# A change to a kernel

A Trainium2 kernel in raw Bass. Each change is traced through the code before it is run; then its result is given, and at the end why.

## The inputs

From the reference program:

~~~python
D_MODEL = 1024
BATCH = 1
SEQ = 512
DEPTH = 1
N_MEM = 256
D_MIX = D_MODEL
D_MLSTM = D_MIX // 2
N_MLSTM_HEADS = 4
MLSTM_HEAD_DIM = D_MLSTM // N_MLSTM_HEADS
MLSTM_CHUNK = 128
CONV_WIDTH = 5
D_GMLP = D_MIX - D_MLSTM
N_GMLP_GROUPS = 4
GMLP_GROUP_DIM = D_GMLP // N_GMLP_GROUPS
GMLP_CHUNK = 128
N_GATES = 4 * N_MLSTM_HEADS
PROJ_COLS = 4 * D_MLSTM + N_GATES + 2 * D_GMLP
N_XATTN_HEADS = 4
XATTN_HEAD_DIM = D_MODEL // N_XATTN_HEADS
N_EXPERT_GROUPS = 4
EXPERTS_PER_GROUP = 8
N_EXPERTS = N_EXPERT_GROUPS * EXPERTS_PER_GROUP
TOP_K_IN_GROUP = 2
D_EXPERT = D_MODEL // 2
MOE_BLOCK = 128
RMS_EPS = 1e-6
LN_EPS = 1e-5
NEG_INIT = -1e30
DEPTH_2 = 2
N_BRANCH = 4
BRANCH_WIDTH = 256
HEAD_DIM = 64
N_HEADS = BRANCH_WIDTH // HEAD_DIM
MLA_Q_RANK = 256
MLA_KV_RANK = 128
MLA_NOPE_DIM = 64
MLA_ROPE_DIM = 32
MLA_V_DIM = BRANCH_WIDTH // N_HEADS
ROPE_BASE = 10000.0
CONV_CH = BRANCH_WIDTH
CONV_WIDTH_2 = 31
FORGET_BIAS_INIT = 3.0
Q_BLOCK = 128
N_GROUPS = 4
TOP_K = 2
def setup_inputs(seed=0):
    out = dict(first_inputs(seed))
    for name, value in second_inputs(seed + 1).items():
        if name != "x":
            out[name + "_2"] = value
    return out
def setup_inputs(seed=0):
    import zlib
    import numpy as np
    out = dict(_drawn_inputs(seed))
    spreads = {}
    factors = {'conv_b': 4.621,
     'ln_v_b': 3.822,
     'b_rg': 3.634,
     'b_re': 4.284,
     'b_gate_2': 8.0,
     'b_forget_2': 64.0,
     'mla_q_norm_2': 8.0,
     'mla_kv_norm_2': 8.0,
     'conv_b_2': 5.443,
     'conv_ln_g_2': 8.0,
     'conv_ln_b_2': 7.07,
     'b_router_group_2': 6.294,
     'b_router_expert_2': 5.291}
    for name, (base, spread) in spreads.items():
        noise = np.random.default_rng([zlib.crc32(name.encode()), seed]).standard_normal(out[name].shape)
        drawn = base * np.exp(spread * noise) if base else spread * noise
        out[name] = jnp.asarray(drawn.astype(out[name].dtype))
    for name, factor in factors.items():
        out[name] = (out[name] * factor).astype(out[name].dtype)
    return out
~~~

## The kernel

This version passes the check below. Parts that the changes do not touch are left out, as marked.

~~~python
from contextlib import ExitStack
import numpy as np
import concourse.bass as bass
from concourse import mybir
from concourse.alu_op_type import AluOpType as ALU
P = 128
F32 = mybir.dt.float32
F32R = mybir.dt.float32r
HI, LO = 0, 1
I32 = mybir.dt.int32
U32 = mybir.dt.uint32
ACT = mybir.ActivationFunctionType
AX_X = mybir.AxisListType.X
BIG = 1e30
D = 1024
S = 512
DC = D // P
TT = S // P
# ... lines 19 to 21 left out
SLOTS = 64
# ... lines 23 to 25 left out
class Stage:
# ... lines 27 to 30 left out
    def sb(self, name, shape, dtype=F32, side=None):
        return self.stack.enter_context(self.nc.sbuf_tensor(f"{self.name}_{name}", shape, dtype, side=side))
    def sem(self, name):
        handle = self.nc.alloc_semaphore(f"{self.name}_{name}")
        self.sems.append(handle)
        return handle
# ... lines 37 to 44 left out
        self.engine, self.semaphore, self.count = engine, semaphore, 0
# ... lines 46 to 49 left out
def cols(ap, n):
    return ap.unsqueeze(len(ap.shape)).to_broadcast(list(ap.shape) + [n])
class Item:
    def __init__(self, chunk, operands, rows, n, engine, out):
        self.chunk, self.operands, self.rows, self.n, self.engine, self.out = chunk, operands, rows, n, engine, out
WIDTH = 256
FIRST = 4
def dense(nc, name, k, chunks, items, raw_ring=3, side=None, before=None, act_side=None, pe_side=None, banks=8,
          act_item=None, sp_side=None):
    ps = k["ps"]
    widest = max(c.shape[2] for c in chunks)
    deepest = max(c.shape[1] for c in chunks)
    last_item = {it.chunk: i for i, it in enumerate(items)}
    nth, counts = [], {"act": 0, "dve": 0}
    for it in items:
        counts[it.engine] += 1
# ... lines 66 to 71 stand in the diff
        landed = [st.sem(f"weights_landed{i}") for i in range(raw_ring)]
        first_high_ready = st.sem("first_high_ready")
        first_low_ready = st.sem("first_low_ready")
        high_ready = st.sem("high_ready")
        low_ready = st.sem("low_ready")
        bank_full = st.sem("bank_full")
        emptied = {"act": st.sem("emptied_by_act"), "dve": st.sem("emptied_by_dve")}
        def raw_of(c):
            return raw[:, c % raw_ring, 0:chunks[c].shape[1], 0:chunks[c].shape[2]]
        def part_of(c, part):
            return w[:, c % 2, part, 0:chunks[c].shape[1], 0:chunks[c].shape[2]]
        def wait_low(engine, c):
            if c == 0:
                engine.wait_ge(first_low_ready, first)
            else:
# ... lines 87 to 117 stand in the diff
                    if pe_side is not None:
                        pe_side(pe, i)
# ... lines 120 to 139 stand in the diff
                    if c + 1 < len(chunks):
                        high(c + 1)
                    for i, it in enumerate(items):
                        if it.chunk == c and it.engine == "act":
                            act.wait_ge(bank_full, i + 1)
                            it.out(nc.scalar, ps[0:it.rows, i % banks, 0:it.n]).then_inc(emptied["act"], 1)
                        if it.chunk == c and act_item is not None:
# ... lines 147 to 150 left out
            def _(dve):
                def first_low(n):
                    dve.wait_ge(first_high_ready, n + 1)
                    span = slice(n * step, (n + 1) * step)
                    nc.vector.tensor_tensor(part_of(0, LO)[:, span], raw_of(0)[:, span], part_of(0, HI)[:, span],
                                            ALU.subtract).then_inc(first_low_ready, 1)
                def low(c):
                    dve.wait_ge(high_ready, c)
                    nc.vector.tensor_tensor(part_of(c, LO), raw_of(c), part_of(c, HI), ALU.subtract).then_inc(low_ready, 1)
# ... lines 160 to 167 stand in the diff
                    if c + 1 < len(chunks):
                        low(c + 1)
                    for i, it in enumerate(items):
                        if it.chunk == c and it.engine == "dve":
                            dve.wait_ge(bank_full, i + 1)
                            it.out(nc.vector, ps[0:it.rows, i % banks, 0:it.n]).then_inc(emptied["dve"], 1)
# ... lines 174 to 177 left out
PARTS = ((HI, HI), (HI, LO), (LO, HI))
def by_token(chunk, hT, t, a, b, engine, out, kc=DC):
    return Item(chunk, lambda w: [(hT[:, p, c, t * P:(t + 1) * P], w[:, q, c, a:b]) for c in range(kc) for p, q in PARTS],
                P, b - a, engine, out)
def by_feature(chunk, hT, a, engine, out, n=S, kc=DC):
    return Item(chunk, lambda w: [(w[:, p, c, a:a + P], hT[:, q, c, 0:n]) for c in range(kc) for p, q in PARTS],
                P, n, engine, out)
class TurnSplit:
# ... lines 186 to 202 stand in the diff
        high = self.dst[:, HI, c, :]
        if self.bias is None:
            self.nc.scalar.activation(high, self.bank(c), ACT.Identity, scale=scale).then_inc(self.high_ready, 1)
            return
# ... lines 207 to 211 left out
        self.nc.scalar.activation(high, self.bank(c), ACT.Identity, scale=scale, bias=bias).then_inc(self.high_ready, 1)
        act.wait_ge(self.high_ready, c + 1)
        self.nc.scalar.activation(self.spare[:, c, :], high, ACT.Identity, scale=-1.0, bias=bias).then_inc(self.away_ready, 1)
    def low(self, dve, c):
        vec = self.nc.vector
        low, high = self.dst[:, LO, c, :], self.dst[:, HI, c, :]
        if self.bias is not None and c % 2 == 1:
            dve.wait_ge(self.high_ready, c + 1)
            vec.tensor_tensor(low, self.spare[:, c, :], high, ALU.subtract).then_inc(self.low_ready, 1)
            return
        if self.bias is not None:
            n = c + 1
            dve.wait_ge(self.full, n + 1)
            vec.tensor_scalar(self.spare[:, n, :], self.bank(n), self.factor[:, n:n + 1], self.bias[:, n:n + 1], ALU.mult,
                              ALU.add).then_inc(self.whole_ready, 1)
            dve.wait_ge(self.away_ready, c // 2 + 1)
            vec.scalar_tensor_tensor(low, self.bank(c), self.factor[:, c:c + 1], self.spare[:, c, :], ALU.mult,
                                     ALU.add).then_inc(self.low_ready, 1)
            return
        dve.wait_ge(self.high_ready, c + 1)
        if self.factor is None:
            vec.tensor_tensor(low, self.bank(c), high, ALU.subtract).then_inc(self.low_ready, 1)
        else:
            vec.scalar_tensor_tensor(low, self.bank(c), self.factor[:, c:c + 1], high, ALU.mult,
                                     ALU.subtract).then_inc(self.low_ready, 1)
# ... lines 237 to 245 stand in the diff
                                  scale=self.factor).then_inc(self.high_ready, 1)
    def low(self, dve, c):
        dve.wait_ge(self.high_ready, c + 1)
        self.nc.vector.scalar_tensor_tensor(self.dst[:, LO, c, :], self.src[:, c, :], self.factor,
                                            self.dst[:, HI, c, :], ALU.mult, ALU.subtract).then_inc(self.low_ready, 1)
def turn_split(nc, name, k, tiles, src, dst, n, factor=None):
    turned = TurnSplit(nc, k, tiles, src, dst, n, factor)
# ... lines 253 to 274 left out
def rms_rows(nc, name, parts, eps, loads=()):
    with Stage(nc, name) as st:
        junk = st.sb("junk", [P, max(width for _, _, _, width in parts)])
        ss = [st.sb(f"ss{n}", [P, 4, tiles]) for n, (_, _, tiles, _) in enumerate(parts)]
        squared, mean_ready, root_ready, chain = (st.sem(n) for n in ("squared", "mean_ready", "root_ready", "dve_chain"))
        act_chain, landed = st.sem("act_chain"), st.sem("landed")
        with nc.Block() as block:
            @block.sync
            def _(sp):
                for dst, src in loads:
                    sp.dma_start(dst, src).then_inc(landed, 16)
                if loads:
                    sp.wait_ge(landed, 16 * len(loads))
            @block.scalar
            def _(act):
                link = Chain(act, act_chain)
                for n, (x, h, tiles, width) in enumerate(parts):
                    for t in range(tiles):
# ... lines 293 to 299 left out
            def _(dve):
                link = Chain(dve, chain)
                dve.wait_ge(squared, 1)
                for n, (x, h, tiles, width) in enumerate(parts):
# ... lines 304 to 323 left out
def attention(nc, name, k, kind, units, query, key, value, out, dv, scale, branches=None):
    ps, ident, vec, sca = k["ps"], k["ident"], nc.vector, nc.scalar
    U = len(units)
    late = 1 if kind in ("stick", "mlstm") else 0
    with Stage(nc, name) as st:
# ... lines 329 to 338 left out
        first = st.sem("logits_ready")
# ... lines 340 to 360 left out
        with nc.Block() as block:
# ... lines 362 to 366 left out
            def _(pe):
                for n in range(steps):
                    if n < U:
                        u = units[n]
                        wait(pe, first if kind != "mlstm" and u.mask is not None else w_ready, n - 1)
                        qs, ks = query(u.head, u.tile), key(u.head, u.lo, u.hi)
                        pairs = list(zip(qs, ks)) if isinstance(qs, list) else [(qs, ks)]
# ... lines 374 to 400 left out
            def _(act):
# ... lines 402 to 404 left out
                for n in range(steps):
# ... lines 406 to 408 left out
                    if n < U:
                        u = units[n]
                        c = u.column
                        wait(act, first, n + 1)
# ... lines 413 to 441 left out
            def _(dve):
                link = Chain(dve, chain)
                for n in range(steps):
# ... lines 445 to 447 left out
                    if n < U:
# ... lines 449 to 452 left out
                        if kind == "mlstm":
                            link(vec.tensor_tensor_reduce(buf(lg, n), u.row, u.mask, 1.0, -3e38, ALU.add, ALU.max, mx[:, one]))
                            vec.tensor_scalar(nm[:, one], mx[:, one], -1.0, None, ALU.mult)
                            vec.scalar_tensor_tensor(low[:, 0, one], mx[:, one], -1.0, u.shift, ALU.mult,
                                                     ALU.subtract).then_inc(first, 1)
                        elif kind == "stick":
                            wait(dve, sc_full, n + 1)
                            vec.tensor_tensor(buf(lg, n), scores(n), u.mask, ALU.add).then_inc(first, 1)
                        else:
# ... lines 462 to 471 left out
                            vec.tensor_scalar(nm[:, one], mx[:, one], -scale if kind == "softmax" else -1.0, None,
                                              ALU.mult).then_inc(first, 1)
# ... lines 474 to 516 left out
    for n, shape, dt in (("ident", [P, P], F32), ("ones", [P, P], F32), ("before", [P, P], F32), ("upto", [P, P], F32),
                         ("mask_le", [P, 2 * S - P], F32), ("mask_lt", [P, 2 * S - P], F32),
                         ("iota_e", [P, NE], F32), ("group_of", [P, NE], F32), ("iota", [P, SLOTS], F32), ("choice", [P, 2, TT], F32), ("second", [P, 1], F32)):
# ... lines 520 to 599 left out
class ExpertRing:
    def __init__(self, nc, st, w_gate_up, w_down, ff, early):
        self.st, self.w_gate_up, self.w_down, self.ff = st, w_gate_up, w_down, ff
        self.n = 3 * 512 // ff
        self.gu, self.wd = {}, {}
        self.landed = [[st.sem(f"{m}_landed{s}") for m in ("gate_up", "down")] for s in range(self.n)]
# ... lines 606 to 613 left out
    def load(self, sp, e, s, m):
        if m == 0:
            sp.dma_start(self.gu[s][:].rearrange("p m c f -> p (m c f)"),
                         self.w_gate_up[bass.ds(e, 1)].rearrange("e p m c f -> p (e m c f)")).then_inc(self.landed[s][0], 16)
        else:
            sp.dma_start(self.wd[s][:].rearrange("p c f -> p (c f)"),
                         self.w_down[bass.ds(e, 1)].rearrange("e p c f -> p (e c f)")).then_inc(self.landed[s][1], 16)
# ... lines 621 to 644 left out
def moe(nc, name, k, x, rows_dram, scaled, gain, bias, ring, router, norm, alpha=1.0, finish=None):
# ... lines 646 to 649 left out
    HALF = FF // 2
    HF = HALF // P
    ident, ps = k["ident"], k["ps"]
    y_dram = nc.dram_tensor(f"{name}_dram_y", [4 * S, D // 2], F32).ap()
    spare_dram = nc.dram_tensor(f"{name}_dram_spare", [5, SLOTS], F32).ap()
    with Stage(nc, name) as st:
# ... lines 656 to 679 left out
        pairs = st.sb("pairs", [1, 3, 1])
# ... lines 681 to 733 left out
        with nc.Block() as block:
            @block.sync
            def _(sp):
# ... lines 737 to 756 left out
                for t in range(TT):
# ... lines 758 to 761 left out
                    if norm.out is not None and t == 0:
                        for n in range(2):
                            sp.dma_start(norm_rows[:, n], norm.rows[n].partition_broadcast(P)).then_inc(norm_rows_landed, 16)
# ... lines 765 to 770 left out
            def _(pe):
# ... lines 772 to 778 left out
                def turn():
                    here = ident[SLOTS:P, SLOTS:P]
                    nc.tensor.matmul(ps_turn[:, 0:SLOTS], gathered[:, 0:P], here, start=True, stop=True)
                    for c in range(1, DC):
                        last = nc.tensor.transpose(ps_turn[:, c * SLOTS:(c + 1) * SLOTS], gathered[:, c * P:(c + 1) * P],
                                                   here)
                    last.then_inc(turned, 1)
# ... lines 786 to 803 left out
                def expert(turn_, s):
                    pe.wait_ge(ring.landed[s][0], (turn_ + 1) * 16)
                    with pe.Fori(0, blocks_of(pe, turn_ * RING + s)):
                        g = pe.snap(done)
                        pe.wait_ge(xT_ready, g + 1)
                        for q in range(2):
                            span = slice(q * HALF, (q + 1) * HALF)
# ... lines 811 to 820 left out
                        pe.wait_ge(ring.landed[s][1], (turn_ + 1) * 16)
# ... lines 822 to 879 left out
            def _(dve):
# ... lines 881 to 937 left out
                def turn_copy(n):
                    dve.wait_ge(turned, n)
                    view = ps_turn.rearrange("p (c s) -> p c s", c=DC)
                    first = vec.tensor_tensor(xT[:], view, cols(gain, SLOTS), ALU.mult)
                    if bias is None:
                        first.then_inc(xT_ready, 1)
                    else:
                        first.then_inc(xT_scaled, 1)
# ... lines 946 to 1031 left out
            def _(pool):
# ... lines 1033 to 1051 left out
                nc.gpsimd.dma_start(spare_dram[4:5], ident[0:1, 0:SLOTS]).then_inc(rows_gathered[0], 16)
                for n in range(4):
                    nc.gpsimd.dma_start(spare_dram[n:n + 1], ident[0:1, 0:SLOTS]).then_inc(y_stored[n % 2], 16)
# ... lines 1055 to 1067 left out
    def __init__(self, centre, eps, columns, rows, out=None):
        self.centre, self.eps, self.columns, self.rows, self.out = centre, eps, columns, rows, out
# ... lines 1070 to 1085 left out
    ps = k["ps"]
# ... lines 1087 to 1118 left out
                    nc.tensor.matmul(backward, k["after"][:], ls[:, :, after_from:nf], start=True, stop=False)
# ... lines 1120 to 1123 left out
def spread_rows(nc, name, k, r, n, rows):
    ps = k["ps"]
    with Stage(nc, name) as st:
        full = st.sem("bank_full")
        emptied = [st.sem("emptied_by_act"), st.sem("emptied_by_dve")]
        with nc.Block() as block:
            @block.tensor
            def _(pe):
                for j in range(n):
# ... lines 1133 to 1135 left out
                    last.then_inc(full, 1)
            @block.scalar
            def _(act):
                for j in range(0, n, 2):
                    act.wait_ge(full, j + 1)
                    nc.scalar.activation(rows[:, j, :], ps[:, j, :], ACT.Identity)
            @block.vector
            def _(dve):
                for j in range(1, n, 2):
                    dve.wait_ge(full, j + 1)
                    nc.vector.tensor_copy(rows[:, j, :], ps[:, j, :])
def mixer_one(nc, k, x, col, i):
    ps, vec, sca = k["ps"], nc.vector, nc.scalar
    H, DH = 4, P
    with Stage(nc, "mix") as sx:
        hT = sx.sb("hT", [P, 2, DC, S], F32R)
# ... lines 1152 to 1155 left out
        with Stage(nc, "mixa") as sa:
# ... lines 1157 to 1162 left out
            span = lambda lo, hi: [(a, a + WIDTH) for a in range(lo, hi, WIDTH)]
            spans = span(0, 1024) + [(1536, 1800), (1800, 2064)] + span(2576, 3088) + span(2064, 2576) + span(1024, 1536)
            chunks = [chunk_of(w, a, b) for a, b in spans]
            items = []
# ... lines 1167 to 1191 left out
            rows = raw[:, :, 0:S]
# ... lines 1193 to 1212 left out
            def by_dve(dve, c, emptied):
# ... lines 1214 to 1233 left out
                    link(vec.tensor_tensor(gates[:], gates[:], k["rows"]["gate_b"].unsqueeze(1).to_broadcast([P, TT, 16]),
                                           ALU.add))
                    vec.tensor_copy(pair(f), g4[:, :, 1::2, :]).then_inc(f_ready, 1)
                    for t in range(TT):
                        vec.tensor_tensor(o[:, t, :], o[:, t, :], k["rows"]["g_head"], ALU.mult)
# ... lines 1239 to 1267 left out
                if c == 10:
# ... lines 1269 to 1278 left out
                    for j in range(8):
                        dve.wait_ge(rows_full, j + 1)
                        vec.tensor_copy(rows[:, j, :], row_bank(j)).then_inc(rows_ready, 1)
# ... lines 1282 to 1303 left out
                    nc.tensor.matmul(backward, k["after"][:], ls[:, :, 4:8], start=True, stop=False)
# ... lines 1305 to 1331 left out
            for h in range(H):
                for t in range(TT):
# ... lines 1334 to 1336 left out
                    units.append(Unit(h, t, 0, hi, n, k["mask_le"][:, off:off + hi], rows[:, h, 0:hi], b[:, t, h:h + 1]))
                    lo = t * P
                    units.append(Unit(h, t, lo, S, n + 1, k["mask_ge"][:, S - P:S - P + S - lo], rows[:, 4 + h, lo:],
# ... lines 1340 to 1343 left out
            with Stage(nc, "mixg") as st:
# ... lines 1345 to 1348 left out
                with nc.Block() as block:
# ... lines 1350 to 1365 left out
                    def _(dve):
# ... lines 1367 to 1371 left out
                        for t in range(TT):
# ... lines 1373 to 1376 left out
                            for h in range(H):
                                cs = slice(h * P, (h + 1) * P)
                                vec.scalar_tensor_tensor(y[:, t, cs], hs[:, t, cs], ss[:, t, 3, h:h + 1], o[:, t, cs],
                                                         ALU.mult, ALU.mult)
        project_onto(nc, "mixo", k, hT, i["w_out"][0], x, 1.0,
                     TurnSplit(nc, k, TT, lambda t, c: y[:, t, c * P:(c + 1) * P], hT, DC))
def project_onto(nc, name, k, hT, w, x, alpha, before):
    chunks = [chunk_of(w, a, a + WIDTH) for a in range(0, D, WIDTH)]
    items = []
    for c in range(D // WIDTH):
        for t in range(TT):
            xs = x[:, t, c * WIDTH:(c + 1) * WIDTH]
            items.append(by_token(c, hT, t, 0, WIDTH, "dve", lambda eng, src, xs=xs: eng.scalar_tensor_tensor(
                xs, xs, alpha, src, ALU.mult, ALU.add)))
    dense(nc, name, k, chunks, items, before=before)
def project_route(nc, name, k, hT, w_dram, x, alpha, before, router, ring, eps, rows, turned_rows, gain, bias=None,
                  store=None, raw_ring=3, residual=None, first=None):
    ps, vec, sca = k["ps"], nc.vector, nc.scalar
# ... lines 1395 to 1400 stand in the diff
        w = st.sb("w", [P, 2, 2, DC, WIDTH], F32R)
        ring.place(ring.early)
        stats = st.sb("stats", [P, TT, n_chunks, vec.BN_STATS_DIM])
        mv = st.sb("mv", [P, TT, vec.BN_AGGR_DIM])
        r = router.r
        landed = [st.sem(f"weights_landed{n}") for n in range(RAW)]
        skip = 0 if first is None else 1
        raw_of = lambda c: raw[:, (c - skip) % RAW] if c >= skip else first[0]
        first_high_ready, first_low_ready = st.sem("first_high_ready"), st.sem("first_low_ready")
        (router_landed, high_ready, low_ready, bank_full, summed, chain, mean_ready, root_ready, factors_ready, normed,
         turned, out_by_act, out_by_dve, routed, logits_read, hot_ready, ranked) = (st.sem(n) for n in (
             "router_landed", "high_ready", "low_ready", "bank_full", "summed", "dve_chain", "mean_ready", "root_ready",
# ... lines 1413 to 1417 left out
        def wait_low(engine, c):
            if c == 0:
                engine.wait_ge(first_low_ready, FIRST)
            else:
                engine.wait_ge(low_ready, c)
        logits = lambda t: ps[:, 4 + t % 2, 0:NG + NE]
        rank = ps[:, 7, 0:(TT + 1) * NE].rearrange("p (t e) -> p t e", e=NE)
        both = router.both
        with nc.Block() as block:
# ... lines 1427 to 1433 stand in the diff
                    sp.dma_start(dst, src).then_inc(router_landed, 16)
                if residual is not None:
                    sp.wait_ge(before.low_ready, before.n)
                    for n, r_ in enumerate(residual[1]):
                        sp.dma_start(residual[0][:, n], r_.partition_broadcast(P)).then_inc(residual_landed, 16)
                for c in range(RAW + skip, n_chunks):
                    wait_low(sp, c - RAW)
                    load(c)
                ring.load_first(sp, ring.early)
                for t in range(TT):
                    sp.wait_ge(normed, t + 1)
                    sp.dma_start(store[t * P:(t + 1) * P], rows(t)).then_inc(stored[t % 2], 16)
                for n in range(2):
                    sp.wait_ge(stored[n], 16 * TT // 2)
            @block.tensor
# ... lines 1449 to 1465 stand in the diff
                def turn_rows(t):
                    pe.wait_ge(normed, t + 1)
                    if t >= 2:
                        pe.wait_ge(out_by_act, t - 1)
                        pe.wait_ge(out_by_dve, t - 1)
                    for c in range(DC):
                        last = nc.tensor.transpose(ps[:, 2 * (t % 2) + c // 4, c % 4 * P:(c % 4 + 1) * P],
                                                   rows(t)[:, c * P:(c + 1) * P], k["ident"][:])
# ... lines 1474 to 1484 left out
                    last.then_inc(routed, 1)
                def count(t):
                    pe.wait_ge(hot_ready, t + 1)
# ... lines 1488 to 1496 stand in the diff
                turn_rows(0)
                project(n_chunks - 1, TT - 1)
                for t in range(1, TT):
                    turn_rows(t)
                    route(t - 1)
                route(TT - 1)
                for t in range(TT):
                    count(t)
# ... lines 1505 to 1516 stand in the diff
                def norm(t):
                    act.wait_ge(mean_ready, t + 1)
                    sca.activation(r[:, 1, t:t + 1], r[:, 0, t:t + 1], ACT.Sqrt).then_inc(root_ready, 1)
# ... lines 1520 to 1523 left out
                    if bias is None:
                        sca.activation(rows(t), x[:, t, :], ACT.Identity, scale=r[:, 2, t:t + 1]).then_inc(normed, 1)
                    else:
                        sca.activation(rows(t), x[:, t, :], ACT.Identity, scale=r[:, 2, t:t + 1],
                                       bias=r[:, 3, t:t + 1]).then_inc(normed, 1)
                def out(t):
# ... lines 1530 to 1535 left out
                            last = sca.activation(turned_rows[:, t % 2, c, :], src, ACT.Identity, scale=gain[:, c:c + 1])
                        else:
                            last = sca.activation(turned_rows[:, t % 2, c, :], src, ACT.Identity, scale=gain[:, c:c + 1],
                                                  bias=bias[:, c:c + 1])
# ... lines 1540 to 1547 stand in the diff
                    norm(t)
                out(0)
                norm(TT - 1)
                for t in range(1, TT):
                    out(t)
            @block.vector
            def _(dve):
                link = Chain(dve, chain)
                def first_low(n):
                    dve.wait_ge(first_high_ready, n + 1)
                    span = slice(n * step, (n + 1) * step)
                    vec.tensor_tensor(w[:, 0, LO, span], raw_of(0)[:, span], w[:, 0, HI, span], ALU.subtract
                                      ).then_inc(first_low_ready, 1)
                def low(c):
                    dve.wait_ge(high_ready, c)
                    vec.tensor_tensor(w[:, c % 2, LO], raw_of(c), w[:, c % 2, HI], ALU.subtract).then_inc(low_ready, 1)
                def add(c, t):
                    i = c * TT + t
                    xs = x[:, t, c * WIDTH:(c + 1) * WIDTH]
                    if residual is not None:
                        if i == 0:
                            dve.wait_ge(residual_landed, 16 * len(residual[1]))
                        for r_, op in zip(range(len(residual[1])), (ALU.mult, ALU.add)):
                            link(vec.tensor_tensor(xs, xs, residual[0][:, r_, c * WIDTH:(c + 1) * WIDTH], op))
                    dve.wait_ge(bank_full, i + 1)
                    vec.scalar_tensor_tensor(xs, xs, alpha, ps[:, i % 8, 0:WIDTH], ALU.mult, ALU.add).then_inc(summed, 1)
                    dve.wait_ge(summed, i + 1)
                    link(vec.bn_stats(stats[:, t, c, :], xs))
                def factors(t):
                    at = slice(t, t + 1)
# ... lines 1578 to 1618 left out
                    for j in range(2):
                        last = vec.tensor_scalar(router.hot[:, j, t], k["iota_e"][:], eidxf[:, j:j + 1], None, ALU.is_equal)
                    link(last)
                    vec.tensor_tensor(both[:, t], router.hot[:, 0, t], router.hot[:, 1, t], ALU.add).then_inc(hot_ready, 1)
# ... lines 1623 to 1630 stand in the diff
                        add(c, t)
                for t in range(TT):
                    add(n_chunks - 1, t)
                    factors(t)
# ... lines 1635 to 1640 left out
def cross_attention(nc, k, x, col, i, router, ring, rows_dram):
    MT = i["mem"].shape[1] // P
    M = MT * P
    with Stage(nc, "xa") as sx:
        h = sx.sb("h", [P, TT, D])
        hT = sx.sb("hT", [P, 2, DC, S], F32R)
        with Stage(nc, "xb") as sb:
# ... lines 1648 to 1657 left out
            chunks = [chunk_of(wq, a, a + WIDTH) for a in range(0, D, WIDTH)]
            chunks += [chunk_of(wkv, a, a + WIDTH) for a in range(0, 2 * D, WIDTH)]
            items = []
            eng = lambda n: "act" if n % 2 else "dve"
            for c in range(4):
                for j in range(2):
                    items.append(by_feature(c, hT, j * P, eng(j), plain(nc, qT[:, 2 * c + j, :])))
            for c in range(4):
                for j in range(2):
                    items.append(by_feature(4 + c, mT, j * P, eng(j), plain(nc, kT[:, 2 * c + j, :]), n=M))
            for c in range(4):
                for t in range(MT):
                    items.append(by_token(8 + c, mT, t, 0, WIDTH, eng(t), plain(nc, v[:, t, c * WIDTH:(c + 1) * WIDTH])))
            rope = Rope(nc, sb, k)
            dense(nc, "xaw", k, chunks, items, side=lambda dve, c, emptied: rope.angles(dve) if c == 0 else None,
                  act_side=lambda act, c: rope.sines(act) if c == 1 else None,
                  before=TurnSplit(nc, k, TT, lambda t, c: h[:, t, c * P:(c + 1) * P], hT, DC, col("g_xattn")))
# ... lines 1675 to 1680 left out
        project_route(nc, "xao", k, hT, i["w_o_x"][0], x, 1.0,
                      TurnSplit(nc, k, TT, lambda t, c: h[:, t, c * P:(c + 1) * P], hT, DC), router, ring, 1e-6,
                      lambda t: h[:, t % 2, :], h[:, 2:4, :].rearrange("p n (c s) -> p n c s", c=DC), col("g_moe"),
                      store=rows_dram, raw_ring=2)
# ... lines 1685 to 1713 left out
def token_mixer(nc, name, k, x, col, i, l, router, ring, rows_dram, norm):
    ps, vec, sca = k["ps"], nc.vector, nc.scalar
    alpha = (2.0 * 2) ** 0.25
    H = 4
    with Stage(nc, name) as sx:
        hT = sx.sb("hT", [P, 2, DC, S], F32R)
        merged = sx.sb("merged", [P, DC, S])
        sbqk = sx.sb("sbqk", [P, 4, S])
        first_landed = sx.sem("first_landed")
        first_raw = sbqk[:].rearrange("p j (h n) -> p (j h) n", n=WIDTH)
        with Stage(nc, name + "a") as sa:
# ... lines 1725 to 1732 left out
            with Stage(nc, name + "v") as sc:
# ... lines 1734 to 1758 left out
                chunks = [chunk_of(w, a, b) for a, b in spans]
                eng = lambda n: "act" if n % 2 else "dve"
                items = []
# ... lines 1762 to 1783 left out
                        return e.tensor_tensor(fxf[:, t, :], src[:, 256:260], k["rows"][f"b_forget{l}"], ALU.add)
# ... lines 1785 to 1955 left out
            with Stage(nc, name + "m") as sm:
                qkT = sm.sb("qkT", [96, 2 * H, S])
                v = v_m
                with Stage(nc, name + "mv") as st:
                    full = st.sem("bank_full")
                    with nc.Block() as block:
# ... lines 1962 to 1965 left out
                        def _(pe):
                            for j in range(2 * H):
                                src = (qf if j < H else kf)
                                for t in range(TT):
                                    last = nc.tensor.transpose(ps[0:96, j, t * P:(t + 1) * P], src[:, t, j % H, :], k["ident"][:])
                                last.then_inc(full, 1)
                        @block.scalar
                        def _(act):
                            for j in range(0, 2 * H, 2):
                                act.wait_ge(full, j + 1)
                                sca.activation(qkT[:, j, :], ps[0:96, j, :], ACT.Identity)
                        @block.vector
                        def _(dve):
                            for j in range(1, 2 * H, 2):
                                dve.wait_ge(full, j + 1)
# ... lines 1981 to 1992 left out
            with Stage(nc, name + "f") as sf:
                b = sf.sb("b", [P, TT, 4])
                r = sf.sb("r", [P, TT, 4])
                rows = sf.sb("rows", [P, 4, S])
# ... lines 1997 to 2013 left out
class GatedBranches:
    ORDER = (2, 0, 1, 3)
    RAW, SPLIT = 3, 2
    def __init__(self, nc, name, k, st, hT, merged, w_gates, w_branch, half_b, minus_b, yT):
        self.nc, self.name, self.k, self.hT, self.merged = nc, name, k, hT, merged
# ... lines 2019 to 2027 left out
        self.landed = [st.sem(f"{name}_landed{n}") for n in range(self.RAW)]
# ... lines 2029 to 2038 left out
    def load(self, sp, u):
        b, a = self.ORDER[u // DC], u % DC * P
        slot = u % self.RAW
        if u >= self.RAW:
            sp.wait_ge(self.low_ready, u - self.RAW + 1)
        sp.dma_start(self.raw[:, slot, 0:DC], self.w_gates[:, :, b * D + a:b * D + a + P]).then_inc(self.landed[slot], 16)
        sp.dma_start(self.raw[:, slot, DC:], self.w_branch[b, :, :, a:a + P]).then_inc(self.landed[slot], 16)
# ... lines 2046 to 2051 left out
    def pe_steps(self, pe, until):
        ps, nc = self.k["ps"], self.nc
        for piece in range(self.next["pe"], until):
            u, part = piece // 3, piece % 3
            w = self.w[:, u % self.SPLIT]
            if part == 0:
                pe.wait_ge(self.low_ready, u + 1)
# ... lines 2059 to 2076 left out
    def high(self, act, u):
        act.wait_ge(self.landed[u % self.RAW], 32 * (u // self.RAW + 1))
        if u >= self.SPLIT:
            act.wait_ge(self.proj_full, u - self.SPLIT + 1)
        self.nc.scalar.copy(self.w[:, u % self.SPLIT, HI], self.raw[:, u % self.RAW]).then_inc(self.high_ready, 1)
    def low(self, dve, u):
        dve.wait_ge(self.high_ready, u + 1)
        self.nc.vector.tensor_tensor(self.w[:, u % self.SPLIT, LO], self.raw[:, u % self.RAW],
                                     self.w[:, u % self.SPLIT, HI], ALU.subtract).then_inc(self.low_ready, 1)
# ... lines 2086 to 2150 left out
def program(nc, i, out, dump=None):
    with ExitStack() as ctx:
        ps = ctx.enter_context(nc.psum_tensor("ps", [P, 8, 512], F32))
# ... lines 2154 to 2175 left out
                k["after"] = s1.sb("after", [P, P])
# ... lines 2177 to 2218 left out
        for n, src in (("b_gate", "b_gate_2"), ("q_norm", "mla_q_norm_2"), ("kv_norm", "mla_kv_norm_2"),
                       ("conv_w2", "conv_w_2"), ("conv_b2", "conv_b_2"), ("ln_g2", "conv_ln_g_2"), ("ln_b2", "conv_ln_b_2"),
                       ("ln1_g", "ln1_g_2"), ("ln1_b", "ln1_b_2")):
# ... lines 2222 to 2228 left out
        for n, src in (("b_forget", "b_forget_2"), ("ln1_g", "ln1_g_2"), ("ln1_b", "ln1_b_2"), ("ln2_g", "ln2_g_2"),
                       ("ln2_b", "ln2_b_2")):
# ... lines 2231 to 2235 left out
def by_partition(w):
    layers, experts, rows, width = w.shape
# ... lines 2238 to 2262 left out
~~~

## The check

Each version is built for the chip and then run in the instruction-level simulator with its race detector on. The run must end, and the outputs must be finite and agree with the reference within bounds. A version can fail by a data race, a semaphore race, a deadlock, NaN or inf, wrong values, a read of memory that it has not written, or a refusal by the build. The simulator fills memory that was never written with NaN and refuses most reads of bytes that still belong to an earlier tile.

## Change 1, to the kernel above

~~~diff
--- before.py
+++ after.py
@@ -66,6 +66,9 @@
         nth.append(counts[it.engine])
     first = FIRST if before is not None else 1
     step = chunks[0].shape[1] // first
+    GROUP = 0 if before is None else 2
+    if before is not None:
+        before.reserve(GROUP)
     with Stage(nc, name) as st:
         raw = st.sb("raw", [P, raw_ring, deepest, widest])
         w = st.sb("w", [P, 2, 2, deepest, widest], F32R)
@@ -87,31 +90,47 @@
                 engine.wait_ge(low_ready, c)
         if before is not None:
             before.begin(st)
+        def landings(c):
+            return c // raw_ring + (first if c % raw_ring == 0 else 1)
         with nc.Block() as block:
             @block.sync
             def _(sp):
                 for c, dram in enumerate(chunks):
                     if c >= raw_ring:
                         wait_low(sp, c - raw_ring)
-                    sp.dma_start(raw_of(c), dram).then_inc(landed[c % raw_ring], 16)
+                    pieces = [slice(n * step, (n + 1) * step) for n in range(first)] if c == 0 else [slice(0, dram.shape[1])]
+                    for piece in pieces:
+                        sp.dma_start(raw_of(c)[:, piece], dram[:, piece]).then_inc(landed[c % raw_ring], 16)
                     if c == raw_ring - 1 and sp_side is not None:
                         sp_side(sp)
             @block.tensor
             def _(pe):
                 if before is not None:
-                    before.pe(pe)
+                    for c in range(min(before.lead, before.n)):
+                        before.turn(c)
+                    group = [(it, it.operands(w[:, 0])) for it in items[:GROUP]]
+                    for q in range(before.n):
+                        pe.wait_ge(before.low_ready, q + 1)
+                        if q % step == 0:
+                            pe.wait_ge(first_low_ready, q // step + 1)
+                        for i, (it, pairs) in enumerate(group):
+                            for j in range(q * len(PARTS), (q + 1) * len(PARTS)):
+                                last = nc.tensor.matmul(ps[0:it.rows, i, 0:it.n], *pairs[j], start=j == 0, stop=j == len(pairs) - 1)
+                            if q == before.n - 1:
+                                last.then_inc(bank_full, 1)
+                        if q + before.lead < before.n:
+                            before.turn(q + before.lead)
+                    for i in range(GROUP):
+                        if pe_side is not None:
+                            pe_side(pe, i)
                 for i, it in enumerate(items):
+                    if i < GROUP:
+                        continue
                     if i >= banks:
                         pe.wait_ge(emptied[items[i - banks].engine], nth[i - banks])
                     pairs = it.operands(w[:, it.chunk % 2])
-                    if i > 0 or before is None:
-                        wait_low(pe, it.chunk)
+                    wait_low(pe, it.chunk)
                     for j, (stationary, moving) in enumerate(pairs):
-                        if i == 0 and before is not None and j % len(PARTS) == 0:
-                            q = j // len(PARTS)
-                            pe.wait_ge(before.low_ready, q + 1)
-                            if q % step == 0:
-                                pe.wait_ge(first_low_ready, q // step + 1)
                         last = nc.tensor.matmul(ps[0:it.rows, i % banks, 0:it.n], stationary, moving,
                                                 start=j == 0, stop=j == len(pairs) - 1)
                     last.then_inc(bank_full, 1)
@@ -120,20 +139,19 @@
             @block.scalar
             def _(act):
                 def first_high(n):
-                    if n == 0:
-                        act.wait_ge(landed[0], 16)
+                    act.wait_ge(landed[0], 16 * (n + 1))
                     span = slice(n * step, (n + 1) * step)
                     nc.scalar.copy(part_of(0, HI)[:, span], raw_of(0)[:, span]).then_inc(first_high_ready, 1)
                 def high(c):
-                    act.wait_ge(landed[c % raw_ring], 16 * (c // raw_ring + 1))
+                    act.wait_ge(landed[c % raw_ring], 16 * landings(c))
                     if c >= 2:
                         act.wait_ge(bank_full, last_item[c - 2] + 1)
                     nc.scalar.copy(part_of(c, HI), raw_of(c)).then_inc(high_ready, 1)
                 if before is not None:
                     for c in range(before.n):
                         before.high(act, c)
-                        if c >= before.n - first:
-                            first_high(c - before.n + first)
+                        if c % step == step - 1:
+                            first_high(c // step)
                 else:
                     first_high(0)
                 for c in range(len(chunks)):
@@ -160,8 +178,8 @@
                 if before is not None:
                     for c in range(before.n):
                         before.low(dve, c)
-                        if c >= before.n - first:
-                            first_low(c - before.n + first)
+                        if c % step == step - 1:
+                            first_low(c // step)
                 else:
                     first_low(0)
                 for c in range(len(chunks)):
@@ -186,17 +204,22 @@
     def __init__(self, nc, k, tiles, src, dst, n, factor=None, bias=None, spare=None):
         self.nc, self.k, self.tiles, self.src, self.dst, self.n, self.factor = nc, k, tiles, src, dst, n, factor
         self.bias, self.spare = bias, spare
+        self.reserved, self.lead = 0, n
+    def reserve(self, n):
+        self.reserved, self.lead = n, 8 - n
     def begin(self, st):
         self.full, self.high_ready, self.low_ready = (st.sem(n) for n in ("turn_full", "turn_high_ready", "turn_low_ready"))
         if self.bias is not None:
             self.away_ready, self.whole_ready = st.sem("turn_away_ready"), st.sem("turn_whole_ready")
     def bank(self, c):
-        return self.k["ps"][:, c, 0:self.tiles * P]
+        return self.k["ps"][:, self.reserved + c % (8 - self.reserved), 0:self.tiles * P]
+    def turn(self, c):
+        for t in range(self.tiles):
+            last = self.nc.tensor.transpose(self.bank(c)[:, t * P:(t + 1) * P], self.src(t, c), self.k["ident"][:])
+        last.then_inc(self.full, 1)
     def pe(self, pe):
         for c in range(self.n):
-            for t in range(self.tiles):
-                last = self.nc.tensor.transpose(self.bank(c)[:, t * P:(t + 1) * P], self.src(t, c), self.k["ident"][:])
-            last.then_inc(self.full, 1)
+            self.turn(c)
     def high(self, act, c):
         act.wait_ge(self.full, c + 1)
         scale = 1.0 if self.factor is None else self.factor[:, c:c + 1]
@@ -237,9 +260,12 @@
 class Split:
     def __init__(self, nc, src, dst, factor):
         self.nc, self.src, self.dst, self.factor, self.n = nc, src, dst, factor, src.shape[1]
+        self.lead = self.n
+    def reserve(self, n):
+        pass
     def begin(self, st):
         self.high_ready, self.low_ready = st.sem("split_high_ready"), st.sem("split_low_ready")
-    def pe(self, pe):
+    def turn(self, c):
         pass
     def high(self, act, c):
         self.nc.scalar.activation(self.dst[:, HI, c, :], self.src[:, c, :], ACT.Identity,
@@ -1395,6 +1421,8 @@
     chunks = [chunk_of(w_dram, a, a + WIDTH) for a in range(0, D, WIDTH)]
     n_chunks, RAW = len(chunks), raw_ring
     step = DC // FIRST
+    GROUP = 2 if first is None else TT
+    before.reserve(GROUP)
     last_of = lambda c: (c + 1) * TT
     with Stage(nc, name) as st:
         raw = st.sb("raw", [P, RAW, DC, WIDTH])
@@ -1427,7 +1455,9 @@
             @block.sync
             def _(sp):
                 def load(c):
-                    sp.dma_start(raw_of(c), chunks[c]).then_inc(landed[(c - skip) % RAW], 16)
+                    pieces = [slice(n * step, (n + 1) * step) for n in range(FIRST)] if c == 0 else [slice(0, DC)]
+                    for piece in pieces:
+                        sp.dma_start(raw_of(c)[:, piece], chunks[c][:, piece]).then_inc(landed[(c - skip) % RAW], 16)
                 for c in range(skip, RAW + skip):
                     load(c)
                 for dst, src in router.loads:
@@ -1449,17 +1479,11 @@
             def _(pe):
                 def project(c, t):
                     i = c * TT + t
-                    if i > 0:
-                        wait_low(pe, c)
+                    wait_low(pe, c)
                     if i >= 8:
                         pe.wait_ge(summed, i - 7)
                     pairs = [(hT[:, p, q, t * P:(t + 1) * P], w[:, c % 2, r_, q, :]) for q in range(DC) for p, r_ in PARTS]
                     for j, (stationary, moving) in enumerate(pairs):
-                        q = j // len(PARTS)
-                        if i == 0 and j % len(PARTS) == 0:
-                            pe.wait_ge(before.low_ready, q + 1)
-                            if q % step == 0:
-                                pe.wait_ge(first_low_ready, q // step + 1)
                         last = nc.tensor.matmul(ps[:, i % 8, 0:WIDTH], stationary, moving,
                                                 start=j == 0, stop=j == len(pairs) - 1)
                     last.then_inc(bank_full, 1)
@@ -1488,9 +1512,22 @@
                     nc.tensor.matmul(rank[:, t, :], k["before"][:], both[:, t, :], start=t == 0, stop=False)
                     nc.tensor.matmul(rank[:, t + 1:TT + 1, :], k["ones"][:], both[:, t:t + 1, :].to_broadcast([P, TT - t, NE]),
                                      start=False, stop=t == TT - 1).then_inc(ranked, 1)
-                before.pe(pe)
+                for c in range(min(before.lead, before.n)):
+                    before.turn(c)
+                for q in range(DC):
+                    pe.wait_ge(before.low_ready, q + 1)
+                    if q % step == 0:
+                        pe.wait_ge(first_low_ready, q // step + 1)
+                    for t in range(GROUP):
+                        for p, r_ in PARTS:
+                            last = nc.tensor.matmul(ps[:, t, 0:WIDTH], hT[:, p, q, t * P:(t + 1) * P], w[:, 0, r_, q, :],
+                                                    start=q == 0 and p == r_, stop=q == DC - 1 and p == LO)
+                        if q == DC - 1:
+                            last.then_inc(bank_full, 1)
+                    if q + before.lead < before.n:
+                        before.turn(q + before.lead)
                 for c in range(n_chunks - 1):
-                    for t in range(TT):
+                    for t in range(GROUP if c == 0 else 0, TT):
                         project(c, t)
                 for t in range(TT - 1):
                     project(n_chunks - 1, t)
@@ -1505,12 +1542,15 @@
             @block.scalar
             def _(act):
                 def first_high(n):
-                    if n == 0:
-                        act.wait_ge(landed[0] if first is None else first[1], 16)
+                    if first is None:
+                        act.wait_ge(landed[0], 16 * (n + 1))
+                    elif n == 0:
+                        act.wait_ge(first[1], 16)
                     span = slice(n * step, (n + 1) * step)
                     sca.copy(w[:, 0, HI, span], raw_of(0)[:, span]).then_inc(first_high_ready, 1)
                 def high(c):
-                    act.wait_ge(landed[(c - skip) % RAW], 16 * ((c - skip) // RAW + 1))
+                    act.wait_ge(landed[(c - skip) % RAW], 16 * ((c - skip) // RAW + (
+                        FIRST if first is None and c % RAW == 0 else 1)))
                     if c >= 2:
                         act.wait_ge(bank_full, last_of(c - 2))
                     sca.copy(w[:, c % 2, HI], raw_of(c)).then_inc(high_ready, 1)
@@ -1540,8 +1580,8 @@
                     last.then_inc(out_by_act, 1)
                 for c in range(before.n):
                     before.high(act, c)
-                    if c >= before.n - FIRST:
-                        first_high(c - before.n + FIRST)
+                    if c % step == step - 1:
+                        first_high(c // step)
                 for c in range(1, n_chunks):
                     high(c)
                 for t in range(TT - 1):
@@ -1623,8 +1663,8 @@
                 link(vec.memset(router.gpad[:], -BIG * 1e8))
                 for c in range(before.n):
                     before.low(dve, c)
-                    if c >= before.n - FIRST:
-                        first_low(c - before.n + FIRST)
+                    if c % step == step - 1:
+                        first_low(c // step)
                 for c in range(n_chunks - 1):
                     low(c + 1)
                     for t in range(TT):
~~~

### Trace

1. The hunks, in order.
   - `dense`: `GROUP` is 0 or 2, and `before.reserve(GROUP)` moves the transpose banks.
   - `dense`, sync: chunk 0 is loaded by `first` DMAs into slices of `raw` slot 0, all incrementing `landed[0]`; `landings(c)` is new.
   - `dense`, tensor: up to `lead` turns, then items 0 and 1 accumulated together in banks 0 and 1, with the remaining turns interleaved.
   - `dense`, scalar: `first_high(n)` waits `16 * (n + 1)` on `landed[0]`; it now runs at `c % step == step - 1`.
   - `dense`, vector: `first_low` at the same points.
   - `TurnSplit`: `reserve`, `lead`, rotating `bank(c)`, `turn`. `Split`: stub methods.
   - `project_route`: `GROUP` is 2 or TT = 4; split load, grouped matmuls, piecewise wait, changed counts and placement of `first_high`/`first_low`.

2. Bank reservation. With `reserved` = 2, `bank(c)` is 2 + c % 6: c = 0..5 take banks 2..7, c = 6 takes 2, c = 7 takes 3. With 4 reserved, c = 0..3 take 4..7 and c = 4..7 take them again. Matmuls use banks 0..1 or 0..3, disjoint. Does turn 6 overwrite bank 2 while it is being read? PE issues `before.turn(q + before.lead)` at q = 0 only after `pe.wait_ge(before.low_ready, 1)`. Without bias, `low(0)` waits `high_ready` 1, so ACT's read is over, and DVE's own read is the one that increments. With bias and even c, `low` waits `away_ready`, whose producer itself waits `high_ready` c + 1. With odd c, `low` waits `high_ready`, and DVE's read of `bank(n)` into `spare` precedes `away_ready`-gated work; it is one instruction among earlier ones on DVE. The `spare` value is read by that odd `low`, whose wait on `whole_ready` would lie in lines 207 to 211, left out. For the slots shown, reuse is guarded by `low_ready`.

3. Could the interleaving deadlock? In `project_route` with DC = 8, step = 2, GROUP = 2: PE issues turns 0..5. ACT runs `high(0)`, `high(1)`, `first_high(0)`; DVE runs `low(0)`, `low(1)`, `first_low(0)`. PE at q = 0 needs `low_ready` 1 and `first_low_ready` 1: both reachable without further turns. At q = 2 it needs `first_low_ready` 2, from c = 3. With bias, even c needs `full` c + 2: `low(6)` needs turn 7, issued at q = 1. With lead 4, `low(4)` needs turn 5, issued at q = 1, and `low(2)` needs turn 3, issued at the start. At the last trip, q = 7, `first_low(3)` was already asked for at q = 6 and follows `low(7)`, whose turn went out by q = 3. No cycle.

4. Grouped accumulation. In `dense`, `pairs[j]` for j from 3q to 3q + 2 are the PARTS of contraction slice q; start at j = 0, stop at the last. In `project_route`, `start=q == 0 and p == r_` is true only for (HI, HI), the first of PARTS; `p == LO` is true only for the last. Each group has its own bank, so the zero region described by the Trainium skill's PSUM page does not join them. `bank_full` rises in item order, to 1, 2 (or 4), and later items start at `GROUP`. Item 2 writes bank 2 after PE has waited `low_ready` for every q and so after every read of that bank. The sums are right.

5. Slot counts for later chunks. With `raw_ring` = 3 and first = 4, slot 0 gets 4 DMAs for chunk 0 and one for chunk 3: `landings(3)` = 1 + 4 = 5, so 80, matching. `landings(1)` = 1, 16. With `before` None, first = 1 and `landings(3)` = 2. In `project_route` with `RAW` 2 and skip 0, c = 2 gives 1 + 4 = 5. When `first` is passed, skip is 1 and `load(0)` never runs; `first[1]` is waited for at 16 once. Final totals are exact.

6. The piecewise loads. SP runs
   `for piece in pieces: sp.dma_start(raw_of(c)[:, piece], dram[:, piece]).then_inc(landed[c % raw_ring], 16)`
   with four pieces for c = 0, each two of the eight contraction slices, and no wait between them. ACT runs `act.wait_ge(landed[0], 16 * (n + 1))` for n = 0..3 and then copies slice n. Does a count of 16 mean that piece 0 has landed?

7. The Trainium skill's DMA page says a DMA's 16 increments come one from each engine that it uses, the engines finishing independently, and that for two DMAs in flight on one semaphore a wait for 16·(k+1) can pass before DMA k has fully landed, since the next DMA's early completions fill the count. Here 128 partitions give k = 16. With 15 engines done with piece 0 and one engine already done with piece 1, `landed[0]` is 16 while the partitions of the sixteenth engine still lack piece 0. ACT would then copy `raw` bytes still being written. The same holds at 32 and 48. Only 64 is unambiguous, as all four pieces are then complete.

8. Is there another ordering that closes it? `first_high(0)` comes after `high(0)` and `high(1)`, which wait on `full` from PE only; these say nothing about the DMA. SP issues all four back to back, and issuing order on one queue is not completion order by that page. The old line waited for 16 of a single DMA, which was sound. Other printed users of a semaphore with several DMAs in flight wait for the total: `16 * len(loads)` in `rms_rows`, `32 * (u // self.RAW + 1)` in `GatedBranches.high`. The partial wait is new here.

9. The same pattern stands in `project_route` when `first is None`: `load(0)` issues four DMAs on `landed[0]`, and `first_high(n)` waits `16 * (n + 1)`. The `xao` call passes no `first`, so it takes that path.

10. Weighing. Banks, accumulation flags, counts and the order of turns hold by steps 2 to 5. The fault in steps 6 to 9 is in the program on every schedule: the waits at 16, 32 and 48 can be met by increments of different DMAs. A race detector that examines semaphores would be expected to report that wait first; the unordered read of `raw` is the same fault seen as data. The remaining doubt is whether the detector treats DMAs of one queue as completing in order. The forecast is a semaphore race on `landed[0]`.

Verdict before the run: it fails with a semaphore race (chance of passing: 14 in 100).

### Result

The version failed with a semaphore race.

~~~text
SemaphoreRace: Activation (I-1392) waits for semaphore $117 mixw_weights_landed0 >= 16, which can be met by SP (I-212) (incremented it to 16) and also by SP (I-215) (incremented it to 64): on hardware the wait may pass after either.
~~~

## Trying a fix

Step 7 found it: `mixw_weights_landed0` is `landed[0]` in `dense`, Activation I-1392 waits for 16, and SP I-212 and I-215 are likely the first and fourth pieces. Each piece needs its own semaphore, likewise in `project_route` (step 9); later slot counts shrink accordingly.

~~~diff
--- before.py
+++ after.py
@@ -74,4 +74,5 @@
         w = st.sb("w", [P, 2, 2, deepest, widest], F32R)
         landed = [st.sem(f"weights_landed{i}") for i in range(raw_ring)]
+        piece_landed = [landed[0]] + [st.sem(f"piece_landed{i}") for i in range(1, first)]
         first_high_ready = st.sem("first_high_ready")
         first_low_ready = st.sem("first_low_ready")
@@ -91,6 +92,4 @@
         if before is not None:
             before.begin(st)
-        def landings(c):
-            return c // raw_ring + (first if c % raw_ring == 0 else 1)
         with nc.Block() as block:
             @block.sync
@@ -100,6 +99,7 @@
                         wait_low(sp, c - raw_ring)
                     pieces = [slice(n * step, (n + 1) * step) for n in range(first)] if c == 0 else [slice(0, dram.shape[1])]
-                    for piece in pieces:
-                        sp.dma_start(raw_of(c)[:, piece], dram[:, piece]).then_inc(landed[c % raw_ring], 16)
+                    for n, piece in enumerate(pieces):
+                        mark = piece_landed[n] if c == 0 else landed[c % raw_ring]
+                        sp.dma_start(raw_of(c)[:, piece], dram[:, piece]).then_inc(mark, 16)
                     if c == raw_ring - 1 and sp_side is not None:
                         sp_side(sp)
@@ -140,9 +140,9 @@
             def _(act):
                 def first_high(n):
-                    act.wait_ge(landed[0], 16 * (n + 1))
+                    act.wait_ge(piece_landed[n], 16)
                     span = slice(n * step, (n + 1) * step)
                     nc.scalar.copy(part_of(0, HI)[:, span], raw_of(0)[:, span]).then_inc(first_high_ready, 1)
                 def high(c):
-                    act.wait_ge(landed[c % raw_ring], 16 * landings(c))
+                    act.wait_ge(landed[c % raw_ring], 16 * (c // raw_ring + 1))
                     if c >= 2:
                         act.wait_ge(bank_full, last_item[c - 2] + 1)
@@ -1433,4 +1433,5 @@
         r = router.r
         landed = [st.sem(f"weights_landed{n}") for n in range(RAW)]
+        piece_landed = [landed[0]] + [st.sem(f"piece_landed{n}") for n in range(1, FIRST if first is None else 1)]
         skip = 0 if first is None else 1
         raw_of = lambda c: raw[:, (c - skip) % RAW] if c >= skip else first[0]
@@ -1457,6 +1458,7 @@
                 def load(c):
                     pieces = [slice(n * step, (n + 1) * step) for n in range(FIRST)] if c == 0 else [slice(0, DC)]
-                    for piece in pieces:
-                        sp.dma_start(raw_of(c)[:, piece], chunks[c][:, piece]).then_inc(landed[(c - skip) % RAW], 16)
+                    for n, piece in enumerate(pieces):
+                        mark = piece_landed[n] if c == 0 else landed[(c - skip) % RAW]
+                        sp.dma_start(raw_of(c)[:, piece], chunks[c][:, piece]).then_inc(mark, 16)
                 for c in range(skip, RAW + skip):
                     load(c)
@@ -1544,5 +1546,5 @@
                 def first_high(n):
                     if first is None:
-                        act.wait_ge(landed[0], 16 * (n + 1))
+                        act.wait_ge(piece_landed[n], 16)
                     elif n == 0:
                         act.wait_ge(first[1], 16)
@@ -1550,6 +1552,5 @@
                     sca.copy(w[:, 0, HI, span], raw_of(0)[:, span]).then_inc(first_high_ready, 1)
                 def high(c):
-                    act.wait_ge(landed[(c - skip) % RAW], 16 * ((c - skip) // RAW + (
-                        FIRST if first is None and c % RAW == 0 else 1)))
+                    act.wait_ge(landed[(c - skip) % RAW], 16 * ((c - skip) // RAW + 1))
                     if c >= 2:
                         act.wait_ge(bank_full, last_of(c - 2))
~~~

Each piece's wait now counts only its own DMA. Piece 0 stays on `landed[0]`; the next load into slot 0 follows `first_low_ready` reaching its total, hence after every piece wait, so `c // raw_ring + 1` is exact again. Up to three more semaphores per stage are needed, a small risk. The larger doubt is a second fault in the bank rotation or in left-out users of the banks, which the early stop in `mixw` would have hidden. Chance of passing: 83 in 100.

The patched version passed the check.

The run confirms that one semaphore for each piece removes the race on `landed[0]`, and that no second fault shows in the simulator; the patched version was not run on a chip. It cures the fault and adds no order beyond each piece's own landing: the piecewise start stays, at the price of up to three semaphores per stage. The `project_route` hunk was not tested alone, so that part is not proven separately.

## Why change 1 failed

The rule that decides it is on the Trainium skill's DMA page: a DMA's engines finish independently, so with several DMAs in flight on one semaphore no count of it below the full total shows by itself that a given one has landed. Before the change a single DMA filled `raw` slot 0 before the wait for 16, and the next DMA into that slot came after `wait_low`. A chip could be harmed too: by that page ACT can copy bytes of `raw` that have not landed; the page reports such stale reads on trn2 in one test program.

The trace in hindsight. The forecast of the trace was right, and steps 6 and 7 decided it. Step 8's "wait on `full` from PE only" is false as general words: the printed bias branch of `high` also waits for `high_ready`, though that says nothing about the DMA, so the finding stands. The doubt in step 10, whether the detector takes DMAs of one queue as completing in order, is settled for this wait: it does not take the increments of the pieces in flight on `landed[0]` as coming in order. Step 9's second site in `project_route` is changed the same way in the patched version. Step 2 is wrong to give the odd `low` a wait on `whole_ready` in lines 207 to 211: those lines belong to `high`, and the odd `low` is printed whole, with a wait on `high_ready` alone. The bank reuse of step 2 and the accumulation of step 4 stand unchanged in the patched version, which the check accepted.

To carry over. When a consumer starts before all of several DMAs in flight have landed, check that the DMA it needs shares its semaphore with no other that may be in flight together with it; on a semaphore that such DMAs share no count below their full total shows by itself what has landed.
